# A change to a kernel

A Trainium2 kernel in Tile for eight cores. Each change is traced through the code before it is run; then its result is given, and at the end why.

## The inputs

From the reference program:

~~~python
D_MODEL = 2048
BATCH = 1
SEQ = 512
DEPTH = 1
CHUNK = 64
WINDOW = 128
WINDOW_CHUNKS = WINDOW // CHUNK
ROPE_THETA = 10000.0
EPS = 1e-6
Q_BLOCK = 128
MASK_VALUE = -1e30
A_HEADS = 16
A_KV_HEADS = 2
A_HEAD_DIM = 64
A_WIDTH = A_HEADS * A_HEAD_DIM
B_HEADS = 8
B_Q_LORA = 512
B_KV_LORA = 256
B_NOPE = 128
B_ROPE = 64
B_V = 128
B_WIDTH = B_HEADS * B_V
MIX_WIDTH = A_WIDTH + B_WIDTH
A_Q_COLS = A_WIDTH
A_K_COLS = A_KV_HEADS * A_HEAD_DIM
A_V_COLS = A_KV_HEADS * A_HEAD_DIM
A_G_COLS = A_WIDTH
B_CQ_COLS = B_Q_LORA
B_CKV_COLS = B_KV_LORA
B_KR_COLS = B_ROPE
B_G_COLS = B_WIDTH
IN_COLS = A_Q_COLS + A_K_COLS + A_V_COLS + A_G_COLS + B_CQ_COLS + B_CKV_COLS + B_KR_COLS + B_G_COLS
kernel_name = "hybrid_swa_sink_mla_gated_block"
_drawn_inputs = setup_float32
def setup_float32(seed: int = 0) -> dict:
    key = jax.random.key(0)
    ks = jax.random.split(key, 10)
    f32 = jnp.float32
    x = jax.random.normal(ks[0], (BATCH, SEQ, D_MODEL), f32)
    norm_in_w = 1.0 + 0.02 * jax.random.normal(ks[1], (D_MODEL,), f32)
    w_in = jax.random.normal(ks[2], (D_MODEL, IN_COLS), f32) * D_MODEL ** -0.5
    sinks_a = jax.random.normal(ks[3], (A_HEADS,), f32)
    q_a_norm_w = 1.0 + 0.02 * jax.random.normal(ks[4], (B_Q_LORA,), f32)
    w_q_b = jax.random.normal(ks[5], (B_Q_LORA, B_HEADS * (B_NOPE + B_ROPE)), f32) * B_Q_LORA ** -0.5
    kv_a_norm_w = 1.0 + 0.02 * jax.random.normal(ks[6], (B_KV_LORA,), f32)
    w_kv_b = jax.random.normal(ks[7], (B_KV_LORA, B_HEADS * (B_NOPE + B_V)), f32) * B_KV_LORA ** -0.5
    w_out = jax.random.normal(ks[8], (MIX_WIDTH, D_MODEL), f32) * MIX_WIDTH ** -0.5
    final_norm_w = 1.0 + 0.02 * jax.random.normal(ks[9], (D_MODEL,), f32)
    return {"x": x, "norm_in_w": norm_in_w, "w_in": w_in, "sinks_a": sinks_a,
            "q_a_norm_w": q_a_norm_w, "w_q_b": w_q_b, "kv_a_norm_w": kv_a_norm_w,
            "w_kv_b": w_kv_b, "w_out": w_out, "final_norm_w": final_norm_w}
def setup_float32(seed=0):
    import zlib
    import numpy as np
    out = dict(_drawn_inputs(seed))
    spreads = {}
    factors = {'norm_in_w': 8.0,
     'sinks_a': 8.0,
     'q_a_norm_w': 8.0,
     'kv_a_norm_w': 8.0,
     'final_norm_w': 2.786}
    for name, (base, spread) in spreads.items():
        noise = np.random.default_rng([zlib.crc32(name.encode()), seed]).standard_normal(out[name].shape)
        drawn = base * np.exp(spread * noise) if base else spread * noise
        out[name] = __import__('jax').numpy.asarray(drawn.astype(out[name].dtype))
    for name, factor in factors.items():
        out[name] = (out[name] * factor).astype(out[name].dtype)
    return out
def setup_inputs():
    return {k: jnp.asarray(v).astype(jnp.bfloat16) for k, v in setup_float32(0).items()}
~~~

## The kernel

This version passes the check below. Parts that the changes do not touch are left out, as marked.

~~~python
import numpy as np
import concourse.bass as bass
from concourse import mybir
from concourse.libnrt import PhysicalAddress
from concourse.replica_groups import get_dma_mask_from_physical, logical_to_physical_core_id
F32 = mybir.dt.float32
F16 = mybir.dt.float16
BF16 = mybir.dt.bfloat16
ALU = mybir.AluOpType
ACTF = mybir.ActivationFunctionType
AX = mybir.AxisListType
GROUPS = [list(range(8))]
EPS = 1e-6
S = 512
P = 128
ALL8 = ("core_a", "core_b", "hbm")
G4 = ("core_b", "hbm")
TILE_OF = {(0, 0): 0, (1, 0): 1, (1, 1): 2, (0, 1): 3}
SCHEDULE = """
selects stat1 lat_send0 diag1 rin_bc1 lat_sq0 lat_send1 lat_sq1 loads_a q_0 lsq_mm lsq_send loads_b exp_table
q_4 hn3 q_8 hk q_tab hn0 k_mm hn2 q_12 rq rk_dg vb_mm q_raw hn1 k_raw g2_0 vb_ev rk_mm q_cos q_rot k_rope
kn_mm rk_ev q_sin rqp q_bd g2_4 v_order kn_ev wqr_cp A0S A1S kr_mm A0M qr_mm kr_ev A1M va_mm A0X kr_rot g2_8
qr_ev kr_rope va_ev g2_12 loads_d A0N A1X qr_rot A0T qr_rope qn_mm kr_order1 g2_th A1N kr_order0 A0E g3_0
qn_ev g2_sil A0V B0S0 A0G B0S1 B1S1 B0M0 g3_4 B0M1 B0X0 B1M1 B0X1 A1T B1S0 A1E B0N0 g3_8 B0N1 B1X1 B1M0 B0T1
B0T0 B1N1 A1V B0E1 g3_12 B0E0 B1X0 A1G B1T1 B1N0 g3_th B0V0 B0V1 o1a B1E1 g3_sil B0G B1T0 o0a B1E0 sqrt_table
B1V0 B1V1 o2a B1G o0b o1b ys0 o2b ys1 o3a ys2 yr0 o3b yf0 yr1 ys3 yr2 yf1 yf2 yr3 yf3
"""
ON_POOL = ('hn1',)
ON_VECTOR = ('B0E0', 'B1E0', 'k_raw', 'qr_ev')
def input_shard_spec():
    return {
        "w_q_b": (None, G4),
        "w_kv_b": (None, G4),
        "w_out": (None, ALL8),
        "sinks_a": (G4,),
        "final_norm_w": (ALL8,),
    }
def _tables():
    pos = np.arange(S, dtype=np.float32)
    inv = (1.0 / (np.float32(10000.0) ** (np.arange(0, 64, 2, dtype=np.float32) / np.float32(64)))).astype(np.float32)
    ang = pos[:, None] * inv[None, :]
    cos = np.concatenate([np.cos(ang).T] * 4, 0)
    sin = np.concatenate([np.sin(ang).T] * 4, 0)
    rot = np.zeros((P, P), np.float32)
    for m in range(P):
        if m % 64 < 32:
            rot[m + 32, m] = -1.0
        else:
            rot[m - 32, m] = 1.0
    eye = np.eye(P, dtype=np.float32)
    small = np.concatenate([eye, 0.5 * eye, rot], 1)
    full = np.concatenate([cos, sin], 1)[0:32]
    mask = []
    for hf in range(2):
        toks = np.concatenate([np.arange(P) + P * hf, np.arange(P) + P * (3 - hf)])
        m = np.zeros((8, 3 * P), np.float32)
        for j in range(2):
            for q in range(P):
                m[toks[P * j + q] // 64, P * j + q] = 65504.0
        if hf == 0:
            m[0, 2 * P:] = 1.0
        mask.append(m)
    f = lambda a: np.ascontiguousarray(a).astype(np.float16)
    return f(small), f(full), f(np.concatenate(mask, 0))
def kernel(tc, ins, outs):
    with tc.sbuf_pool(name="sb", bufs=1) as sb, tc.psum_pool(name="ps", bufs=8) as pp, tc.manual_schedule():
        _body(tc, ins, outs, sb, pp)
def _body(tc, ins, outs, sb, pp):
    nc = tc.nc
    out = outs[0]
    x, w_in = ins["x"], ins["w_in"]
    names = ("small", "full", "mask")
    small_d, full_d, mask_d = [nc.inline_tensor(a, "tab_" + n) for a, n in zip(_tables(), names)]
    def bank(name):
        return pp.tile([P, 512], F32, name=name, tag="b")
    def st(shape, dt, name):
        return sb.tile(shape, dt, name=name)
    xs = st([P, 2, 2048], BF16, "xs")
    W = [st([P, 16, 256], BF16, f"w{i}") for i in range(4)]
    Wkr = st([P, 16, 64], BF16, "wkr")
    small = st([P, 3 * P], F16, "small")
    full32 = st([32, 1024], F16, "full32")
    full = st([P, 1024], F16, "full")
    maskL = st([8, 3 * P], F16, "maskL")
    nrm = st([16, P], BF16, "nrm")
    nrm2 = st([6, P], BF16, "nrm2")
    wqb = st([P, 4, 384], BF16, "wqb")
    wkvb = st([P, 2, 512], BF16, "wkvb")
    wout = st([P, 16, 256], BF16, "wout")
    xsl = st([P, 4, 256], BF16, "xsl")
    fwB = st([P, 256], BF16, "fwb")
    skb = st([P, 4], BF16, "skb")
    ident = small[:, 0:P]
    hident = small[:, P:2 * P]
    rotm = small[:, 2 * P:3 * P]
    ones16 = st([P, 256], F16, "ones16")
    nc.vector.memset(ones16[:], 1.0)
    nw = st([P, 24], F32, "nw")
    nc.vector.memset(nw[:], 1.0)
    act0 = st([P, 1], F32, "act0")
    nc.scalar.dma_start(out=small[:], in_=small_d[:, :])
    nc.scalar.activation(out=act0[:], in_=nw[:, 0:1], func=ACTF.Sqrt)
    nc.scalar.dma_start(out=nrm[:], in_=ins["norm_in_w"].rearrange("(k p) -> k p", p=P))
    nc.scalar.dma_start(out=full32[:], in_=full_d[:, :])
    r = nc.sync.partition_id()
    hf = nc.sync.snap(r // 4)
    g = nc.sync.snap(r % 4)
    tA = nc.sync.snap(hf * P)
    tB = nc.sync.snap(384 - hf * P)
    win_v = w_in.rearrange("(k p) c -> p k c", p=P)
    for j, off in enumerate((tA, tB)):
        for c in range(2):
            nc.sync.dma_start(out=xs[:, j, 1024 * c:1024 * c + 1024], in_=x[0, bass.ds(off, P), 1024 * c:1024 * c + 1024])
    lat_off = nc.sync.snap(g * 256 + 2304 - ((g + 1) // 4) * 2048, min_val=1024, max_val=2816)
    g256 = nc.sync.snap(g * 256)
    for c in range(4):
        nc.sync.dma_start(out=W[0][:, 4 * c:4 * c + 4, :], in_=win_v[:, 4 * c:4 * c + 4, bass.ds(lat_off, 256)])
    for c in range(2):
        nc.sync.dma_start(out=W[1][:, 8 * c:8 * c + 8, :], in_=win_v[:, 8 * c:8 * c + 8, bass.ds(g256, 256)])
    mhalf = st([P, 4], F32, "mhalf")
    nc.gpsimd.memset(mhalf[:], -0.5)
    pid_g = nc.gpsimd.partition_id()
    nc.gpsimd.dma_start(out=nrm2[0:4, :], in_=ins["q_a_norm_w"].rearrange("(k p) -> k p", p=P))
    nc.gpsimd.dma_start(out=nrm2[4:6, :], in_=ins["kv_a_norm_w"].rearrange("(k p) -> k p", p=P))
    nc.gpsimd.dma_start(out=maskL[:], in_=mask_d[bass.ds(nc.gpsimd.snap((pid_g // 4) * 8), 8), :])
    nc.gpsimd.dma_start(out=skb[:], in_=ins["sinks_a"][:].unsqueeze(0).broadcast_to([P, 4]))
    epsc = st([P, 1], F32, "epsc")
    nc.vector.memset(epsc[:], EPS)
    onesb = st([P, 1], BF16, "onesb")
    nc.vector.memset(onesb[:], 1.0)
    kbm = st([8, S], F32, "kbm")
    nc.vector.memset(kbm[:], -65504.0)
    qrM = [st([P, 256], F16, f"qrM{h}") for h in range(2)]
    kM = [st([P, S], F16, f"kM{h}") for h in range(2)]
    for h in range(2):
        other = slice(64 - 64 * h, P - 64 * h)
        nc.gpsimd.memset(qrM[h][other, :], 0.0)
        nc.gpsimd.memset(kM[h][other, :], 0.0)
    maskA = st([8, 64], BF16, "maskA")
    nc.vector.memset(maskA[:], -1e30)
    Qbd = st([P, 2, 4, P], F16, "Qbd")
    nc.vector.memset(Qbd[:], 0.0)
    ka = st([P, 64 + S], F16, "ka")
    kb = st([P, 64 + S], F16, "kb")
    kTw = [st([P, 192], F16, f"kTw{j}") for j in range(2)]
    nc.vector.memset(ka[:, 0:64], 0.0)
    nc.vector.memset(kb[:, 0:64], 0.0)
    vTp = st([P, 64 + S], F16, "vTp")
    nc.vector.memset(vTp[:, 0:64], 0.0)
    nc.gpsimd.affine_select(out=kM[1][0:8, :].rearrange("p (c k) -> p c k", k=64), in_=kbm[:].rearrange("p (c k) -> p c k", k=64),
                            pattern=[[1, 8], [0, 64]], compare_op=ALU.is_gt, fill=0.0, base=0, channel_multiplier=-1)
    nc.gpsimd.tensor_copy(out=kM[0][64:72, :], in_=kM[1][0:8, :])
    nc.gpsimd.tensor_copy(out=qrM[0][64:72, :], in_=maskL[:, 0:256])
    nc.gpsimd.tensor_copy(out=qrM[1][0:8, :], in_=maskL[:, 0:256])
    lat = st([P, 4, P], F16, "lat")
    latA = st([P, 8, 512], F16, "latA")
    lsq = st([P, 4], F32, "lsq")
    lsqA = st([P, 8, 4], F32, "lsqA")
    krs = st([P, 64], F16, "krs")
    krA = st([P, 8, 64], F16, "krA")
    mA = [st([P, 2, P], F16, f"mA{j}") for j in range(2)]
    mB = [st([P, 2, P], F16, f"mB{j}") for j in range(2)]
    mAA = [st([P, 8, 256], F16, f"mAA{j}") for j in range(2)]
    mBA = [st([P, 8, 256], F16, f"mBA{j}") for j in range(2)]
    yA = [st([P, 8, 258], BF16, f"yA{t}") for t in range(4)]
    with tc.collective(replica_groups=GROUPS, shared_outs=[latA[:, :, 0:256], latA[:, :, 256:512]] + [t[:] for t in [lsqA, krA] + mAA + mBA + yA], sems=20) as cc:
        sems = list(cc.sems)
        def bcast(dst, src):
            s = sems.pop(0)
            dst = dst if isinstance(dst, bass.AP) else dst[:]
            inc = cc.remote_dma_broadcast_einops(dst, src, remote_sem=s, repeat="R p f -> S p R f")
            cc.wait_inc(s, inc, acquire=[dst])
        def gather(dst):
            sem = sems.pop(0)
            read = {}
            for arm in tc.SwitchCoreId([mybir.EngineType.Pool], n=128):
                rank = arm.logical % 8
                chip = [logical_to_physical_core_id(arm.logical - rank + i) for i in range(8)]
                to = PhysicalAddress.from_phys(chip[0])
                masks = [get_dma_mask_from_physical(c, chip[0]) for c in chip]
                if rank == 0:
                    cc.wait_inc(sem, sum(m.bit_count() for m in masks[1:]), acquire=[dst[:, 1:8, :]])
                    continue
                n = masks[rank].bit_count()
                if n not in read:
                    read[n] = sems.pop(0)
                cc.remote_dma(dst[:, rank, :].bitcast(F32), dst[:, 0, :].bitcast(F32), remote_sem=sem, pid=to.pnc, routing_id=to.rid, dma_engine_mask=masks[rank], local_sem=read[n])
                cc.wait_inc(read[n], n, acquire_for_writing=[dst[:, 0, :]])
        pid = nc.partition_id()
        pids = [e.partition_id() for e in (nc.vector, nc.scalar, nc.sync)]
        hft = nc.tensor.snap(pid // 4)
        gt = nc.tensor.snap(pid % 4)
        gv = nc.vector.snap(pid % 4)
        woff = [nc.tensor.snap(hft * P), nc.tensor.snap(384 - hft * P)]
        woff2 = [nc.tensor.snap(hft * P + 64), nc.tensor.snap(448 - hft * P)]
        hfv = nc.vector.snap(pid // 4)
        wv = [nc.vector.snap(hfv * P), nc.vector.snap(384 - hfv * P)]
        warm = bank("warm")
        def keep_warm(n):
            for _ in range(n):
                nc.tensor.matmul(warm[:, 0:256], ones16[:, 0:P], ones16[:], start=True, stop=True)
        keep_warm(10)
        mine = st([P, 512], F16, "mine")
        rep = st([32, 4, 32], F16, "rep")
        nc.vector.tensor_copy(out=rep[:], in_=ident[0:32, 0:32].unsqueeze(1).broadcast_to([32, 4, 32]))
        def b2(ap):
            return ap.unsqueeze(1).broadcast_to([P, 2, 256])
# ... lines 208 to 216 left out
        def xsq(j, c, e):
            xv = xs[:, j, 512 * c:512 * c + 512]
            acc = ssq[:, j, c:c + 1]
            if e == "a":
                nc.scalar.activation(out=junk[e][:], in_=xv, func=ACTF.Square, accum_out=acc)
            else:
                nc.vector.scalar_tensor_tensor(out=junk[e][:], in0=xv, scalar=1.0, in1=xv, op0=ALU.mult, op1=ALU.mult, accum_out=acc)
        def xred(j):
            nc.vector.tensor_reduce(out=ms[:, j:j + 1], in_=ssq[:, j, :], axis=AX.X, op=ALU.add)
        def xsqrt(j):
            nc.scalar.activation(out=rin[:, j:j + 1], in_=ms[:, j:j + 1], func=ACTF.Sqrt, scale=1.0 / 2048, bias=epsc[:])
        def xdg(j):
            nc.vector.reciprocal(out=rin[:, j:j + 1], in_=rin[:, j:j + 1])
            nc.vector.tensor_scalar(out=dgx[:, j, :], in0=ident, scalar1=rin[:, j:j + 1], scalar2=None, op0=ALU.mult)
        tpx = {}
        def xtr(j, c2):
            for c in (2 * c2, 2 * c2 + 1):
                tpx[j, c] = tp = bank(f"tp{j}{c}")
                for k in range(4):
                    kt = 4 * c + k
                    nc.tensor.matmul(tp[:, P * k:P * k + P], xs[:, j, P * kt:P * kt + P], ident, start=True, stop=True)
        def xev(j, c, e):
            tp = tpx[j, c]
            if e == "v":
                nc.vector.tensor_tensor(out=hR[:, 4 * c:4 * c + 4, P * j:P * j + P], in0=tp[:].rearrange("p (k q) -> p k q", q=P),
                                        in1=nw[:, 4 * c:4 * c + 4].unsqueeze(2).broadcast_to([P, 4, P]), op=ALU.mult)
            else:
                for k in range(4):
                    kt = 4 * c + k
                    nc.scalar.mul(hR[:, kt, P * j:P * j + P], tp[:, P * k:P * k + P], nw[:, kt:kt + 1])
# ... lines 247 to 280 left out
        def latmm(j, c):
            for kt in range(4 * c, 4 * c + 4):
                for cb in range(2):
                    nc.tensor.matmul(lps[j][cb][:, 0:P], W[0][:, kt, P * cb:P * cb + P], hR[:, kt, P * j:P * j + P], start=kt == 0, stop=kt == 15)
        def rin_bc(j):
            js = slice(P * j, P * j + P)
            nc.tensor.matmul(rbp[:, js], ones16[:, 0:P], dgx[:, j, :], start=True, stop=True)
            nc.scalar.copy(out=rinB[:, js], in_=rbp[:, js])
# ... lines 289 to 302 left out
        T = {}
        steps = {}
        def step(f):
            steps[f.__name__] = f
            return f
        def nat(t):
            v = t.rearrange("p (t k) -> p t k", k=P)
            return v[:, 0:4:3, :], v[:, 1:3, :]
        def latk(gg, cb, f):
            return latA[:, 4 * f + gg, :].rearrange("p (j c t) -> p j c t", j=2, c=2)[:, :, cb, :]
        def ev(name, o, i):
            (nc.vector.tensor_copy if name in ON_VECTOR else nc.scalar.copy)(out=o, in_=i)
        sql = st([P, 2, 256], BF16, "sql")
        rk2 = st([P, 2], F32, "rk2")
        def lat_send(j):
            js = slice(P * j, P * j + P)
            for cb in range(2):
                nc.vector.scalar_tensor_tensor(out=lat[:, 2 * j + cb, :], in0=lps[j][cb][:, 0:P], scalar=lw[:, cb:cb + 1], in1=rinB[:, js], op0=ALU.mult, op1=ALU.mult)
            bcast(latA[:, :, 256 * j:256 * j + 256], lat[:, 2 * j:2 * j + 2, :].rearrange("p a b -> p (a b)"))
        def lat_sq(j):
            js = slice(P * j, P * j + P)
            for cb in range(2):
                nc.scalar.activation(out=sql[:, cb, js], in_=lps[j][cb][:, 0:P], func=ACTF.Square)
        for j in range(2):
            steps[f"lat_send{j}"] = lambda j=j: lat_send(j)
            steps[f"lat_sq{j}"] = lambda j=j: lat_sq(j)
        @step
        def stat1():
            xred(1)
            xsqrt(1)
        @step
        def diag1():
            xdg(1)
            nc.vector.tensor_tensor(out=rin2[:], in0=rin[:], in1=rin[:], op=ALU.mult)
        @step
        def rin_bc1():
            rin_bc(1)
        def normalise(c):
            kc = slice(4 * c, 4 * c + 4)
            if f"hn{c}" in ON_POOL:
                for k in range(4 * c, 4 * c + 4, 2):
                    nc.gpsimd.tensor_tensor(out=hT[:, k:k + 2, :], in0=hR[:, k:k + 2, :], in1=b2(rinB[:]), op=ALU.mult)
            else:
                nc.vector.tensor_tensor(out=hT[:, kc, :], in0=hR[:, kc, :], in1=rinB[:].unsqueeze(1).broadcast_to([P, 4, 256]), op=ALU.mult)
        for c in range(4):
            steps[f"hn{c}"] = lambda c=c: normalise(c)
        @step
        def lsq_mm():
            T["sps"] = sps = bank("sps")
            for j in range(2):
                for cb in range(2):
                    nc.tensor.matmul(sps[:, j:j + 1], sql[:, cb, P * j:P * j + P], onesb[:], start=cb == 0, stop=cb == 1)
        @step
        def lsq_send():
            sps = T["sps"]
            nc.vector.tensor_tensor(out=lsq[:, 0:2], in0=sps[:, 0:2], in1=rin2[:], op=ALU.mult)
            nc.scalar.activation(out=rk2[:], in_=lsq[:, 0:2], func=ACTF.Sqrt, scale=1.0 / 256, bias=epsc[:])
            nc.vector.reciprocal(out=lsq[:, 2:4], in_=rk2[:])
            bcast(lsqA, lsq[:])
        def wload(i, k0, k1, gate=None):
            base = {1: 0, 2: 1280, 3: 3136}[i]
            if gate is not None:
                nc.vector.tensor_copy(out=W[i][:, k0, 0:1], in_=gate)
            nc.sync.dma_start(out=W[i][:, k0:k1, :], in_=win_v[:, k0:k1, bass.ds(nc.sync.snap(g256 + base), 256)])
        @step
        def loads_a():
            nc.vector.tensor_copy(out=wkvb[:, 0, 0:1], in_=lat[:, 3, 0:1])
            nc.sync.dma_start(out=wkvb[:], in_=ins["w_kv_b"].rearrange("(k p) c -> p k c", p=P))
        @step
        def loads_b():
            wload(2, 0, 4, lsq[:, 2:3])
            for i in range(4):
                nc.sync.dma_start(out=full[32 * i:32 * i + 32, :], in_=full_d[:, :])
            wload(2, 4, 8)
            nc.sync.dma_start(out=Wkr[:], in_=win_v[:, :, 3072:3136])
            nc.sync.dma_start(out=wqb[:], in_=ins["w_q_b"].rearrange("(k p) c -> p k c", p=P))
            wload(2, 8, 16)
            wload(3, 0, 16)
        @step
        def loads_d():
            nc.vector.tensor_copy(out=xsl[0:64, 0, 0:1], in_=krs[0:64, 32:33])
            nc.sync.dma_start(out=xsl[:], in_=x[0].rearrange("(t p) c -> p t c", p=P)[:, :, bass.ds(nc.sync.snap(r * 256), 256)])
            nc.sync.dma_start(out=fwB[:], in_=ins["final_norm_w"][:].unsqueeze(0).broadcast_to([P, 256]))
            wout_v = ins["w_out"].rearrange("(k p) c -> p k c", p=P)
            for c in range(2):
                nc.sync.dma_start(out=wout[:, 8 * c:8 * c + 8, :], in_=wout_v[:, 8 * c:8 * c + 8, :])
        @step
        def exp_table():
            act1 = st([P, 1], F32, "act1")
            nc.scalar.activation(out=act1[:], in_=act0[:], func=ACTF.Exp)
        krw = st([64, 64], F16, "krw")
        kt1 = st([64, 64], F16, "kt1")
        kt2 = st([64, 64], F16, "kt2")
        g64 = nc.vector.snap(gv * 64)
        hK = st([P, 16, 64], F16, "hK")
        @step
        def hk():
            gp = nc.gpsimd.snap((pid % 4) * 64)
            for k in (0, 8):
                nc.gpsimd.tensor_tensor(out=hK[:, k:k + 8, :], in0=hR[:, k:k + 8, bass.ds(gp, 64)], in1=rinB[:, bass.ds(gp, 64)].unsqueeze(1).broadcast_to([P, 8, 64]), op=ALU.mult)
        @step
        def kr_mm():
            krp = bank("krp")
            for kt in range(16):
                nc.tensor.matmul(krp[0:64, 0:64], Wkr[:, kt, :], hK[:, kt, :], start=kt == 0, stop=kt == 15)
            T["krp"] = krp
        @step
        def kr_ev():
            ev("kr_ev", krw[:], T["krp"][0:64, 0:64])
        @step
        def kr_rot():
            T["krr"] = krr = bank("krr")
            nc.tensor.matmul(krr[0:64, 0:64], rotm[0:64, 0:64], krw[:], start=True, stop=True)
        @step
        def kr_rope():
            krr = T["krr"]
            nc.vector.tensor_tensor(out=kt1[:], in0=krw[:], in1=mine[0:64, 0:256][:, bass.ds(g64, 64)], op=ALU.mult)
            nc.vector.tensor_tensor(out=kt2[:], in0=krr[0:64, 0:64], in1=mine[0:64, 256:512][:, bass.ds(g64, 64)], op=ALU.mult)
            for h in range(2):
                nc.vector.tensor_tensor(out=krs[64 * h:64 * h + 64, :], in0=kt1[:], in1=kt2[:], op=ALU.add)
            bcast(krA, krs[:])
        def kr_order(h):
            pr = slice(64 * h, 64 * h + 64)
            v = kM[h][pr].rearrange("p (c k) -> p c k", k=64)
            nc.gpsimd.tensor_copy(out=v[:, 0:2, :], in_=krA[pr, 0:2, :])
            nc.gpsimd.tensor_copy(out=v[:, 2:6, :], in_=krA[pr, 4:8, :])
            nc.gpsimd.tensor_copy(out=v[:, 6:8, :], in_=krA[pr, 2:4, :])
        for h in range(2):
            steps[f"kr_order{h}"] = lambda h=h: kr_order(h)
        sel = st([P, 3, 2, 64], F16, "sel")
        sk4 = st([P, 2, 2], F32, "sk4")
        nsk4 = st([P, 2, 2], F32, "nsk4")
        def selm(i):
            return sel[:, i].rearrange("p a b -> p (a b)")
        @step
        def selects():
            kvo = nc.gpsimd.snap(((pid % 4) // 2) * 64)
            for i, (src, f) in enumerate(((ident, 0.125), (rotm, 0.125), (ident, 1.0))):
                for a in range(2):
                    nc.gpsimd.tensor_scalar(out=sel[:, i, a, :], in0=src[:, bass.ds(kvo, 64)], scalar1=f, scalar2=None, op0=ALU.mult)
            for h in range(2):
                pr = slice(64 * h, 64 * h + 64)
                sv = skb[pr, :].rearrange("p (a b) -> p b a", b=2)[:, h:h + 1, :].broadcast_to([64, 2, 2])
                nc.gpsimd.tensor_copy(out=sk4[pr], in_=sv)
                nc.gpsimd.tensor_scalar(out=nsk4[pr], in0=sv, scalar1=-1.0, scalar2=None, op0=ALU.mult)
        qraw = st([P, 2, 256], F16, "qraw")
        qt1 = st([P, 2, 256], F16, "qt1")
        qt2 = st([P, 2, 256], F16, "qt2")
        def qproj(k0):
            if k0 == 0:
                T["q"] = [bank("qps0"), bank("qps1")]
            for kt in range(k0, k0 + 4):
                for cb in range(2):
                    nc.tensor.matmul(T["q"][cb][:, 0:256], W[1][:, kt, P * cb:P * cb + P], hR[:, kt, :], start=kt == 0, stop=kt == 15)
        for k0 in range(0, 16, 4):
            steps[f"q_{k0}"] = lambda k0=k0: qproj(k0)
        mineR = st([P, 512], F16, "mineR")
        @step
        def q_tab():
            nc.vector.tensor_tensor(out=mineR[:].rearrange("p (a b) -> p a b", a=2), in0=mine[:].rearrange("p (a b) -> p a b", a=2), in1=b2(rinB[:]), op=ALU.mult)
        @step
        def q_raw():
            for cb in range(2):
                ev("q_raw", qraw[:, cb, :], T["q"][cb][:, 0:256])
        @step
        def q_cos():
            nc.vector.tensor_tensor(out=qt1[:], in0=qraw[:], in1=b2(mineR[:, 0:256]), op=ALU.mult)
        @step
        def q_rot():
            T["qrot"] = bank("qrot")
            nc.tensor.matmul(T["qrot"][:], rotm, qraw[:].rearrange("p a b -> p (a b)"), start=True, stop=True)
        @step
        def q_sin():
            nc.vector.tensor_tensor(out=qt2[:], in0=T["qrot"][:].rearrange("p (a b) -> p a b", a=2), in1=b2(mineR[:, 256:512]), op=ALU.mult)
        @step
        def q_bd():
            for h in range(2):
                pr = slice(64 * h, 64 * h + 64)
                nc.vector.tensor_tensor(out=Qbd[pr, :, :, 64 * h:64 * h + 64], in0=qt1[pr].rearrange("p a (c q) -> p a c q", q=64),
                                        in1=qt2[pr].rearrange("p a (c q) -> p a c q", q=64), op=ALU.add)
        k16 = st([P, 2, S], F16, "k16")
        VA = st([P, 4, P], F16, "VA")
        @step
        def v_order():
            for f in range(2):
                nc.gpsimd.tensor_copy(out=nat(vTp[:, 64:])[f], in_=latk(3, 1, f))
        @step
        def k_mm():
            T["k"] = [bank("kps"), bank("kps2")]
            for i in range(2):
                for f in range(2):
                    nc.tensor.matmul(nat(T["k"][i][:])[f], selm(i), latk(3, 0, f), start=True, stop=True)
        @step
        def k_raw():
            if "k_raw" in ON_VECTOR:
                nc.vector.tensor_tensor(out=ka[:, 64:], in0=T["k"][0][:], in1=full[:, 0:512], op=ALU.mult)
                nc.vector.tensor_tensor(out=kb[:, 64:], in0=T["k"][1][:], in1=full[:, 512:1024], op=ALU.mult)
                return
            for i in range(2):
                nc.scalar.copy(out=k16[:, i, :], in_=T["k"][i][:])
        @step
        def k_rope():
            if "k_raw" not in ON_VECTOR:
                nc.vector.tensor_tensor(out=ka[:, 64:], in0=k16[:, 0, :], in1=full[:, 0:512], op=ALU.mult)
                nc.vector.tensor_tensor(out=kb[:, 64:], in0=k16[:, 1, :], in1=full[:, 512:1024], op=ALU.mult)
            for j in range(2):
                nc.vector.tensor_tensor(out=kTw[j][:], in0=ka[:, bass.ds(wv[j], 192)], in1=kb[:, bass.ds(wv[j], 192)], op=ALU.add)
        @step
        def va_mm():
            T["va"] = vps = bank("vps")
            for j in range(2):
                for c in range(2):
                    nc.tensor.matmul(vps[:, P * (2 * j + c):P * (2 * j + c) + P], vTp[:, bass.ds((woff, woff2)[c][j], P)], selm(2), start=True, stop=True)
        @step
        def va_ev():
            ev("va_ev", VA[:], T["va"][:].rearrange("p (a b) -> p a b", a=4))
        rk = st([P, 4], F32, "rk")
# ... lines 520 to 523 left out
        @step
        def rk_dg():
            nc.vector.tensor_copy(out=rk[:, 0:4:3], in_=lsqA[:, 2, 2:4])
            nc.vector.tensor_copy(out=rk[:, 1:3], in_=lsqA[:, 6, 2:4])
            for t in range(4):
                nc.vector.tensor_scalar(out=dgk[:, t, :], in0=ident, scalar1=rk[:, t:t + 1], scalar2=None, op0=ALU.mult)
        @step
        def rk_mm():
            T["rk"] = bank("rkp")
            nc.tensor.matmul(T["rk"][:], ones16[:, 0:P], dgk[:].rearrange("p t k -> p (t k)"), start=True, stop=True)
        @step
        def rk_ev():
            ev("rk_ev", rkB[:], T["rk"][:])
        @step
        def rq():
            hf4 = nc.vector.snap(hfv * 4)
            nc.vector.tensor_copy(out=sq2[:], in_=lsqA[:, bass.ds(hf4, 2), 0:2])
            nc.vector.tensor_tensor(out=rqs[:], in0=sq2[:, 0, :], in1=sq2[:, 1, :], op=ALU.add)
            nc.vector.tensor_scalar(out=rqs[:], in0=rqs[:], scalar1=192.0 / 512, scalar2=192.0 * EPS, op0=ALU.mult, op1=ALU.add)
        @step
        def rqp():
            nc.gpsimd.tensor_tensor(out=rqs[:], in0=rqs[:], in1=mhalf[:, 0:2], op=ALU.pow)
        wkv_v = wkvb[:].rearrange("p k (h c) -> p k h c", h=2)
        wq_v = wqb[:].rearrange("p k (h c) -> p k h c", h=2)
        kn = st([P, 2, S], F16, "kn")
        VB = st([P, 4, 256], F16, "VB")
# ... lines 550 to 555 left out
        def cq(k):
            v = latA[:, bass.ds(slots[k // 2], 1), :].rearrange("p o (j c t) -> p (o j) c t", j=2, c=2)
            return v[:, :, k % 2, :]
        @step
        def kn_mm():
            T["kn"] = [bank("knp0"), bank("knp1")]
            for h in range(2):
                for f in range(2):
                    for k in range(2):
                        nc.tensor.matmul(nat(T["kn"][h][:])[f], wkvb[:, k, 256 * h:256 * h + P], latk(2, k, f), start=k == 0, stop=k == 1)
        @step
        def kn_ev():
            for h in range(2):
                nc.vector.tensor_tensor(out=kn[:, h, :], in0=T["kn"][h][:], in1=rkB[:], op=ALU.mult)
        @step
        def vb_mm():
            T["vb"] = [bank("vbp0"), bank("vbp1")]
            for f in range(2):
                for j in range(2):
                    for k in range(2):
                        nc.tensor.matmul(T["vb"][f][:, 256 * j:256 * j + 256], latk(2, k, f)[:, j, :], wkv_v[:, k, :, P:256], start=k == 0, stop=k == 1)
        @step
        def vb_ev():
            for f in range(2):
                for j in range(2):
                    t = TILE_OF[(f, j)]
                    v = T["vb"][f][:, 256 * j:256 * j + 256]
                    if "vb_ev" in ON_VECTOR:
                        nc.vector.tensor_scalar(out=VB[:, t, :], in0=v, scalar1=rk[:, t:t + 1], scalar2=None, op0=ALU.mult)
                    else:
                        nc.scalar.mul(VB[:, t, :], v, rk[:, t:t + 1])
        @step
        def wqr_cp():
            nc.gpsimd.tensor_copy(out=wqr[:].rearrange("p k (h c) -> p k h c", h=2), in_=wq_v[:, :, :, P:192])
        @step
        def qr_mm():
            T["qr"] = bank("qrp")
            for k in range(4):
                nc.tensor.matmul(T["qr"][:, 0:256], wqr[:, k, :], cq(k), start=k == 0, stop=k == 3)
        @step
        def qn_mm():
            T["qn"] = bank("qnp")
            for h in range(2):
                for k in range(4):
                    nc.tensor.matmul(T["qn"][:, 256 * h:256 * h + 256], wq_v[:, k, h, 0:P], cq(k), start=k == 0, stop=k == 3)
        @step
        def qr_ev():
            ev("qr_ev", qrw[:], T["qr"][:, 0:256])
        @step
        def qn_ev():
            ev("qn_ev", qn[:], T["qn"][:].rearrange("p (a b) -> p a b", a=2))
        @step
        def qr_rot():
            T["qrr"] = bank("qrr")
            nc.tensor.matmul(T["qrr"][:, 0:256], rotm, qrw[:], start=True, stop=True)
        @step
        def qr_rope():
            nc.vector.tensor_tensor(out=r1[:], in0=qrw[:], in1=mine[:, 0:256], op=ALU.mult)
            nc.vector.tensor_tensor(out=r2[:], in0=T["qrr"][:, 0:256], in1=mine[:, 256:512], op=ALU.mult)
            for h in range(2):
                pr = slice(64 * h, 64 * h + 64)
                nc.vector.tensor_tensor(out=qrM[h][pr, :], in0=r1[pr, :], in1=r2[pr, :], op=ALU.add)
        gps = {}
        th = {i: st([P, 2, 256], F16, f"th{i}") for i in (2, 3)}
        sil = {i: st([P, 2, 256], F16, f"sil{i}") for i in (2, 3)}
        def gate_mm(i, k0):
            if k0 == 0:
                gps[i] = [bank(f"gp{i}0"), bank(f"gp{i}1")]
            for kt in range(k0, k0 + 4):
                for cb in range(2):
                    nc.tensor.matmul(gps[i][cb][:, 0:256], W[i][:, kt, P * cb:P * cb + P], hT[:, kt, :], start=kt == 0, stop=kt == 15)
        def gate_th(i):
            for cb in range(2):
                nc.scalar.activation(out=th[i][:, cb, :], in_=gps[i][cb][:, 0:256], func=ACTF.Tanh, scale=0.5)
        def gate_sil(i):
            for cb in range(2):
                nc.vector.scalar_tensor_tensor(out=sil[i][:, cb, :], in0=th[i][:, cb, :], scalar=1.0, in1=gps[i][cb][:, 0:256], op0=ALU.add, op1=ALU.mult)
        for i in (2, 3):
            for k0 in (0, 4, 8, 12):
                steps[f"g{i}_{k0}"] = lambda i=i, k0=k0: gate_mm(i, k0)
            steps[f"g{i}_th"] = lambda i=i: gate_th(i)
            steps[f"g{i}_sil"] = lambda i=i: gate_sil(i)
        def attn_a(j):
            nm, l, es = [st([P, 4], F32, f"{n}A{j}") for n in ("nm", "l", "es")]
            lh = st([P, 4], F16, f"lhA{j}")
            pa, dg, pt = [st([P, 4, P], F16, f"{n}A{j}") for n in ("pa", "dg", "pt")]
            b = {}
            def S_():
                b["s"] = sp = bank(f"sA{j}")
                for c in range(2):
                    for hp in range(2):
                        u = 2 * c + hp
                        o = sp[:, P * u:P * u + P]
                        m = j == 0 and c == 0
                        nc.tensor.matmul(o, Qbd[:, hp, 2 * j + c, :], kTw[j][:, 64 * c:64 * c + P], start=True, stop=not m)
                        if m:
                            nc.tensor.matmul(o[:, 0:64], maskL[:, 2 * P:3 * P], maskA[:], start=False, stop=True)
            def M():
                nc.vector.tensor_reduce(out=nm[:], in_=b["s"][:].rearrange("p (c k) -> p c k", k=P), axis=AX.X, op=ALU.max, negate=True)
                nc.vector.tensor_tensor(out=nm[:], in0=nm[:], in1=nsk4[:].rearrange("p a b -> p (a b)"), op=ALU.min)
                nc.gpsimd.tensor_tensor(out=es[:], in0=nm[:], in1=sk4[:].rearrange("p a b -> p (a b)"), op=ALU.add)
            def X():
                for u in range(4):
                    nc.scalar.activation(out=pa[:, u, :], in_=b["s"][:, P * u:P * u + P], func=ACTF.Exp, bias=nm[:, u:u + 1], accum_out=l[:, u:u + 1])
                nc.scalar.activation(out=es[:], in_=es[:], func=ACTF.Exp)
            def N():
                nc.vector.tensor_tensor(out=l[:], in0=l[:], in1=es[:], op=ALU.add)
                with nc.allow_low_precision("normaliser of a 16-bit product"):
                    nc.vector.reciprocal(out=lh[:], in_=l[:])
                nc.vector.tensor_tensor(out=dg[:], in0=hident.unsqueeze(1).broadcast_to([P, 4, P]), in1=lh[:].unsqueeze(2).broadcast_to([P, 4, P]), op=ALU.mult)
            def T_():
                b["t"] = bank(f"ptA{j}")
                for u in range(4):
                    nc.tensor.matmul(b["t"][:, P * u:P * u + P], pa[:, u, :], dg[:, u, :], start=True, stop=True)
            def E():
                ev(f"A{j}E", pt[:], b["t"][:].rearrange("p (c k) -> p c k", k=P))
            def V():
                b["o"] = bank(f"oA{j}")
                for c in range(2):
                    nc.tensor.matmul(b["o"][:, 256 * c:256 * c + 256], VA[:, 2 * j + c, :], pt[:, 2 * c:2 * c + 2, :].rearrange("p a b -> p (a b)"), start=True, stop=True)
            def G():
                for h in range(2):
                    pr = slice(64 * h, 64 * h + 64)
                    nc.vector.tensor_tensor(
                        out=mA[j][pr].rearrange("p a (c q) -> p c a q", c=2),
                        in0=b["o"][pr].rearrange("p (c a k) -> p c a k", c=2, a=2)[:, :, :, 64 * h:64 * h + 64],
                        in1=sil[2][pr, :, P * j:P * j + P].rearrange("p a (c q) -> p c a q", c=2), op=ALU.mult)
                bcast(mAA[j], mA[j][:].rearrange("p a b -> p (a b)"))
            for n, f in (("S", S_), ("M", M), ("X", X), ("N", N), ("T", T_), ("E", E), ("V", V), ("G", G)):
                steps[f"A{j}{n}"] = f
        def attn_b(j):
            n = 256 * (j + 1)
# ... lines 688 to 693 left out
            def S_(h):
                b["s", h] = bank(f"sB{j}{h}")
                o = b["s", h][:, 0:n]
                nc.tensor.matmul(o, qn[:, h, qs], kn[:, h, 0:n], start=True, stop=False)
                nc.tensor.matmul(o, qrM[h][:, qs], kM[h][:, 0:n], start=False, stop=True)
            def M(h):
                nc.vector.tensor_reduce(out=nm[:, h:h + 1], in_=b["s", h][:, 0:n], axis=AX.X, op=ALU.max, negate=True)
                nc.vector.tensor_scalar(out=nm[:, h:h + 1], in0=nm[:, h:h + 1], scalar1=rqs[:, j:j + 1], scalar2=None, op0=ALU.mult)
            def X(h):
                nc.scalar.activation(out=pb[:, h, :], in_=b["s", h][:, 0:n], func=ACTF.Exp, bias=nm[:, h:h + 1], scale=rqs[:, j:j + 1], accum_out=l[:, h:h + 1])
            def N(h):
                nc.vector.reciprocal(out=l[:, h:h + 1], in_=l[:, h:h + 1])
                nc.vector.tensor_scalar(out=dg[:, h, :], in0=hident, scalar1=l[:, h:h + 1], scalar2=None, op0=ALU.mult)
            def T_(h):
                b["t", h] = bank(f"ptB{j}{h}")
                for k in range(nb):
                    nc.tensor.matmul(b["t", h][:, P * k:P * k + P], pb[:, h, P * k:P * k + P], dg[:, h, :], start=True, stop=True)
            def E(h):
                ev(f"B{j}E{h}", pt[:, h, :], b["t", h][:, 0:n])
            def V(h):
                if "o" not in b:
                    b["o"] = bank(f"oB{j}")
                for k in range(nb):
                    nc.tensor.matmul(b["o"][:, P * h:P * h + P], VB[:, k, P * h:P * h + P], pt[:, h, P * k:P * k + P], start=k == 0, stop=k == nb - 1)
            def G():
                nc.vector.tensor_tensor(out=mB[j][:], in0=b["o"][:, 0:256].rearrange("p (h q) -> p h q", h=2), in1=sil[3][:, :, qs], op=ALU.mult)
                bcast(mBA[j], mB[j][:].rearrange("p a b -> p (a b)"))
            for n_, f in (("S", S_), ("M", M), ("X", X), ("N", N), ("T", T_), ("E", E), ("V", V)):
                for h in range(2):
                    steps[f"B{j}{n_}{h}"] = lambda f=f, h=h: f(h)
            steps[f"B{j}G"] = G
        for j in range(2):
            attn_a(j)
            attn_b(j)
        @step
        def sqrt_table():
            act2 = st([P, 1], F32, "act2")
            nc.scalar.activation(out=act2[:], in_=epsc[:], func=ACTF.Sqrt)
        yp = {}
        def omm(t, half):
            f, j = {v: k for k, v in TILE_OF.items()}[t]
            if half == 0:
                yp[t] = bank(f"y{t}")
                nc.tensor.matmul(yp[t][:, 0:256], ident, xsl[:, t, :], start=True, stop=False)
            m = (mAA, mBA)[half][j]
            for gg in range(4):
                for a in range(2):
                    i = 8 * half + 2 * gg + a
                    nc.tensor.matmul(yp[t][:, 0:256], m[:, 4 * f + gg, P * a:P * a + P], wout[:, i, :], start=False, stop=i == 15)
        def ysend(t):
            jk = st([P, 256], BF16, f"jk{t}")
            nc.scalar.activation(out=jk[:], in_=yp[t][:, 0:256], func=ACTF.Square, accum_out=yA[t][:, 0, 256:258].bitcast(F32))
            nc.vector.tensor_tensor(out=yA[t][:, 0, 0:256], in0=yp[t][:, 0:256], in1=fwB[:], op=ALU.mult)
            gather(yA[t])
        def yfin(t):
            rs = st([P, 2], F32, f"rs{t}")
            sj = st([P, 8], F32, f"sj{t}")
            of = st([P, 8, 256], BF16, f"of{t}")
            with tc.If(pids[1] == 0):
                nc.scalar.activation(out=sj[:], in_=yA[t][:, :, 256:258].bitcast(F32).rearrange("p r o -> p (r o)"), func=ACTF.Copy, accum_out=rs[:, 0:1])
                nc.scalar.activation(out=rs[:, 1:2], in_=rs[:, 0:1], func=ACTF.Sqrt, scale=1.0 / 2048, bias=epsc[:])
            T["rs", t], T["of", t] = rs, of
        def yscale(t):
            rs, of = T["rs", t], T["of", t]
            parts = [slice(0, 8)] if sum(n.startswith("yf") for n in steps) > 0 else [slice(0, 4), slice(4, 8)]
            with tc.If(pids[0] == 0):
                nc.vector.reciprocal(out=rs[:, 1:2], in_=rs[:, 1:2])
                for c in parts:
                    nc.vector.tensor_scalar(out=of[:, c, :], in0=yA[t][:, c, 0:256], scalar1=rs[:, 1:2], scalar2=None, op0=ALU.mult)
            with tc.If(pids[2] == 0):
                for c in parts:
                    nc.sync.dma_start(out=out[0, P * t:P * t + P, 256 * c.start:256 * c.stop], in_=of[:, c, :].rearrange("p r c -> p (r c)"))
        for t in range(4):
            for half in range(2):
                steps[f"o{t}{'ab'[half]}"] = lambda t=t, half=half: omm(t, half)
            steps[f"ys{t}"] = lambda t=t: ysend(t)
            steps[f"yr{t}"] = lambda t=t: yfin(t)
            steps[f"yf{t}"] = lambda t=t: yscale(t)
        for n in SCHEDULE.split():
            steps.pop(n)()
        assert not steps, list(steps)
~~~

## The check

Each version is built for the chip and then run in the instruction-level simulator with its race detector on. The run must end, and the outputs must be finite and agree with the reference within bounds. A version can fail by a data race, a semaphore race, a deadlock, NaN or inf, wrong values, a read of memory that it has not written, or a refusal by the build. The simulator fills memory that was never written with NaN and refuses most reads of bytes that still belong to an earlier tile. Tile gives a tile its slot at its first write; tiles of one tag take their slots in the order in which the code first writes them, while other ready work may be reordered; a deadlock over slots is found when the kernel is built.

## Change 1, to the kernel above

~~~diff
--- before.py
+++ after.py
@@ -18,15 +18,16 @@
 TILE_OF = {(0, 0): 0, (1, 0): 1, (1, 1): 2, (0, 1): 3}
 SCHEDULE = """
 selects stat1 lat_send0 diag1 rin_bc1 lat_sq0 lat_send1 lat_sq1 loads_a q_0 lsq_mm lsq_send loads_b exp_table
-q_4 hn3 q_8 hk q_tab hn0 k_mm hn2 q_12 rq rk_dg vb_mm q_raw hn1 k_raw g2_0 vb_ev rk_mm q_cos q_rot k_rope
-kn_mm rk_ev q_sin rqp q_bd g2_4 v_order kn_ev wqr_cp A0S A1S kr_mm A0M qr_mm kr_ev A1M va_mm A0X kr_rot g2_8
-qr_ev kr_rope va_ev g2_12 loads_d A0N A1X qr_rot A0T qr_rope qn_mm kr_order1 g2_th A1N kr_order0 A0E g3_0
-qn_ev g2_sil A0V B0S0 A0G B0S1 B1S1 B0M0 g3_4 B0M1 B0X0 B1M1 B0X1 A1T B1S0 A1E B0N0 g3_8 B0N1 B1X1 B1M0 B0T1
-B0T0 B1N1 A1V B0E1 g3_12 B0E0 B1X0 A1G B1T1 B1N0 g3_th B0V0 B0V1 o1a B1E1 g3_sil B0G B1T0 o0a B1E0 sqrt_table
-B1V0 B1V1 o2a B1G o0b o1b ys0 o2b ys1 o3a ys2 yr0 o3b yf0 yr1 ys3 yr2 yf1 yf2 yr3 yf3
+q_4 q_tab q_8 hk hn0 hn2 k_mm hn3 q_12 k_raw rq rk_dg kn_mm q_raw hn1 q_cos q_rot rk_mm q_sin vb_mm rk_ev q_bd
+kr_mm vb_ev k_rope g2_0 v_order wqr_cp kn_ev kr_ev A0S rqp kr_rot qn_mm kr_rope A0M qr_mm g2_4 qr_ev loads_d
+qn_ev A0X kr_order1 qr_rot g2_8 qr_rope kr_order0 A1S A0N B0S1 B0S0 A1M A0T B1S1 B0M1 A1X B1S0 B0M0 g2_12 A0E
+B0X0 B1M0 va_mm g2_th g3_0 A1N va_ev B1X0 B0N0 g3_4 g2_sil B0X1 B1M1 A0V g3_8 A0G B1X1 g3_12 B0N1 B1N0 B1N1
+B0T1 B0T0 g3_th A1T B0E1 B1T1 B0E0 A1E B1T0 g3_sil B0V0 B1E1 B0V1 A1V B1E0 o0a B0G A1G sqrt_table B1V0 B1V1
+o1a B1G o0b o1b ya0 ys0 yq0 o3a ya1 ys1 yq1 o3b o2a ya3 yr0 ys3 yq3 yf0 o2b yr1 ya2 yf1 yq2 ys2 yr3 yf3 yr2
+yf2
 """
 ON_POOL = ('hn1',)
-ON_VECTOR = ('B0E0', 'B1E0', 'k_raw', 'qr_ev')
+ON_VECTOR = ('A0E', 'B0E0', 'B0E1', 'qn_ev')
 def input_shard_spec():
     return {
         "w_q_b": (None, G4),
@@ -53,15 +54,13 @@
     mask = []
     for hf in range(2):
         toks = np.concatenate([np.arange(P) + P * hf, np.arange(P) + P * (3 - hf)])
-        m = np.zeros((8, 3 * P), np.float32)
+        m = np.zeros((8, 2 * P), np.float32)
         for j in range(2):
             for q in range(P):
                 m[toks[P * j + q] // 64, P * j + q] = 65504.0
-        if hf == 0:
-            m[0, 2 * P:] = 1.0
         mask.append(m)
     f = lambda a: np.ascontiguousarray(a).astype(np.float16)
-    return f(small), f(full), f(np.concatenate(mask, 0))
+    return f(small), f(full), f(np.concatenate(mask, 0)), np.array([[-1e30], [0.0]], np.float32)
 def kernel(tc, ins, outs):
     with tc.sbuf_pool(name="sb", bufs=1) as sb, tc.psum_pool(name="ps", bufs=8) as pp, tc.manual_schedule():
         _body(tc, ins, outs, sb, pp)
@@ -69,8 +68,8 @@
     nc = tc.nc
     out = outs[0]
     x, w_in = ins["x"], ins["w_in"]
-    names = ("small", "full", "mask")
-    small_d, full_d, mask_d = [nc.inline_tensor(a, "tab_" + n) for a, n in zip(_tables(), names)]
+    names = ("small", "full", "mask", "pad")
+    small_d, full_d, mask_d, pad_d = [nc.inline_tensor(a, "tab_" + n) for a, n in zip(_tables(), names)]
     def bank(name):
         return pp.tile([P, 512], F32, name=name, tag="b")
     def st(shape, dt, name):
@@ -81,7 +80,8 @@
     small = st([P, 3 * P], F16, "small")
     full32 = st([32, 1024], F16, "full32")
     full = st([P, 1024], F16, "full")
-    maskL = st([8, 3 * P], F16, "maskL")
+    maskL = st([8, 2 * P], F16, "maskL")
+    padA = st([P, 1], F32, "padA")
     nrm = st([16, P], BF16, "nrm")
     nrm2 = st([6, P], BF16, "nrm2")
     wqb = st([P, 4, 384], BF16, "wqb")
@@ -123,6 +123,7 @@
     nc.gpsimd.dma_start(out=nrm2[0:4, :], in_=ins["q_a_norm_w"].rearrange("(k p) -> k p", p=P))
     nc.gpsimd.dma_start(out=nrm2[4:6, :], in_=ins["kv_a_norm_w"].rearrange("(k p) -> k p", p=P))
     nc.gpsimd.dma_start(out=maskL[:], in_=mask_d[bass.ds(nc.gpsimd.snap((pid_g // 4) * 8), 8), :])
+    nc.gpsimd.dma_start(out=padA[:], in_=pad_d[bass.ds(nc.gpsimd.snap(pid_g // 4), 1), :].broadcast_to([P, 1]))
     nc.gpsimd.dma_start(out=skb[:], in_=ins["sinks_a"][:].unsqueeze(0).broadcast_to([P, 4]))
     epsc = st([P, 1], F32, "epsc")
     nc.vector.memset(epsc[:], EPS)
@@ -136,8 +137,6 @@
         other = slice(64 - 64 * h, P - 64 * h)
         nc.gpsimd.memset(qrM[h][other, :], 0.0)
         nc.gpsimd.memset(kM[h][other, :], 0.0)
-    maskA = st([8, 64], BF16, "maskA")
-    nc.vector.memset(maskA[:], -1e30)
     Qbd = st([P, 2, 4, P], F16, "Qbd")
     nc.vector.memset(Qbd[:], 0.0)
     ka = st([P, 64 + S], F16, "ka")
@@ -150,8 +149,8 @@
     nc.gpsimd.affine_select(out=kM[1][0:8, :].rearrange("p (c k) -> p c k", k=64), in_=kbm[:].rearrange("p (c k) -> p c k", k=64),
                             pattern=[[1, 8], [0, 64]], compare_op=ALU.is_gt, fill=0.0, base=0, channel_multiplier=-1)
     nc.gpsimd.tensor_copy(out=kM[0][64:72, :], in_=kM[1][0:8, :])
-    nc.gpsimd.tensor_copy(out=qrM[0][64:72, :], in_=maskL[:, 0:256])
-    nc.gpsimd.tensor_copy(out=qrM[1][0:8, :], in_=maskL[:, 0:256])
+    nc.gpsimd.tensor_copy(out=qrM[0][64:72, :], in_=maskL[:])
+    nc.gpsimd.tensor_copy(out=qrM[1][0:8, :], in_=maskL[:])
     lat = st([P, 4, P], F16, "lat")
     latA = st([P, 8, 512], F16, "latA")
     lsq = st([P, 4], F32, "lsq")
@@ -359,10 +358,8 @@
             nc.scalar.activation(out=rk2[:], in_=lsq[:, 0:2], func=ACTF.Sqrt, scale=1.0 / 256, bias=epsc[:])
             nc.vector.reciprocal(out=lsq[:, 2:4], in_=rk2[:])
             bcast(lsqA, lsq[:])
-        def wload(i, k0, k1, gate=None):
+        def wload(i, k0, k1):
             base = {1: 0, 2: 1280, 3: 3136}[i]
-            if gate is not None:
-                nc.vector.tensor_copy(out=W[i][:, k0, 0:1], in_=gate)
             nc.sync.dma_start(out=W[i][:, k0:k1, :], in_=win_v[:, k0:k1, bass.ds(nc.sync.snap(g256 + base), 256)])
         @step
         def loads_a():
@@ -370,17 +367,19 @@
             nc.sync.dma_start(out=wkvb[:], in_=ins["w_kv_b"].rearrange("(k p) c -> p k c", p=P))
         @step
         def loads_b():
-            wload(2, 0, 4, lsq[:, 2:3])
+            nc.vector.tensor_copy(out=Wkr[:, 0, 0:1], in_=lsq[:, 2:3])
+            nc.sync.dma_start(out=Wkr[:], in_=win_v[:, :, 3072:3136])
+            wload(2, 0, 4)
             for i in range(4):
                 nc.sync.dma_start(out=full[32 * i:32 * i + 32, :], in_=full_d[:, :])
+            nc.sync.dma_start(out=wqb[:], in_=ins["w_q_b"].rearrange("(k p) c -> p k c", p=P))
             wload(2, 4, 8)
-            nc.sync.dma_start(out=Wkr[:], in_=win_v[:, :, 3072:3136])
-            nc.sync.dma_start(out=wqb[:], in_=ins["w_q_b"].rearrange("(k p) c -> p k c", p=P))
             wload(2, 8, 16)
-            wload(3, 0, 16)
         @step
         def loads_d():
-            nc.vector.tensor_copy(out=xsl[0:64, 0, 0:1], in_=krs[0:64, 32:33])
+            nc.vector.tensor_copy(out=W[3][0:64, 0, 0:1], in_=krs[0:64, 32:33])
+            wload(3, 0, 8)
+            wload(3, 8, 16)
             nc.sync.dma_start(out=xsl[:], in_=x[0].rearrange("(t p) c -> p t c", p=P)[:, :, bass.ds(nc.sync.snap(r * 256), 256)])
             nc.sync.dma_start(out=fwB[:], in_=ins["final_norm_w"][:].unsqueeze(0).broadcast_to([P, 256]))
             wout_v = ins["w_out"].rearrange("(k p) c -> p k c", p=P)
@@ -646,11 +645,11 @@
                     for hp in range(2):
                         u = 2 * c + hp
                         o = sp[:, P * u:P * u + P]
-                        m = j == 0 and c == 0
-                        nc.tensor.matmul(o, Qbd[:, hp, 2 * j + c, :], kTw[j][:, 64 * c:64 * c + P], start=True, stop=not m)
-                        if m:
-                            nc.tensor.matmul(o[:, 0:64], maskL[:, 2 * P:3 * P], maskA[:], start=False, stop=True)
+                        nc.tensor.matmul(o, Qbd[:, hp, 2 * j + c, :], kTw[j][:, 64 * c:64 * c + P], start=True, stop=True)
             def M():
+                if j == 0:
+                    pad = b["s"][:].rearrange("p (c k) -> p c k", k=P)[:, 0:2, 0:64]
+                    nc.vector.tensor_scalar(out=pad, in0=pad, scalar1=padA[:], scalar2=None, op0=ALU.add)
                 nc.vector.tensor_reduce(out=nm[:], in_=b["s"][:].rearrange("p (c k) -> p c k", k=P), axis=AX.X, op=ALU.max, negate=True)
                 nc.vector.tensor_tensor(out=nm[:], in0=nm[:], in1=nsk4[:].rearrange("p a b -> p (a b)"), op=ALU.min)
                 nc.gpsimd.tensor_tensor(out=es[:], in0=nm[:], in1=sk4[:].rearrange("p a b -> p (a b)"), op=ALU.add)
@@ -734,17 +733,26 @@
             f, j = {v: k for k, v in TILE_OF.items()}[t]
             if half == 0:
                 yp[t] = bank(f"y{t}")
-                nc.tensor.matmul(yp[t][:, 0:256], ident, xsl[:, t, :], start=True, stop=False)
             m = (mAA, mBA)[half][j]
             for gg in range(4):
                 for a in range(2):
                     i = 8 * half + 2 * gg + a
-                    nc.tensor.matmul(yp[t][:, 0:256], m[:, 4 * f + gg, P * a:P * a + P], wout[:, i, :], start=False, stop=i == 15)
+                    nc.tensor.matmul(yp[t][:, 0:256], m[:, 4 * f + gg, P * a:P * a + P], wout[:, i, :], start=i == 0, stop=i == 15)
+        def yadd(t):
+            T["y", t] = st([P, 256], F32, f"yt{t}")
+            nc.vector.tensor_tensor(out=T["y", t][:], in0=yp[t][:, 0:256], in1=xsl[:, t, :], op=ALU.add)
+        halves = []
+        def ysent(t):
+            halves.append(t)
+            if halves.count(t) == 2:
+                gather(yA[t])
+        def ysquare(t):
+            jk = st([P, 256], BF16, f"jk{t}")
+            nc.scalar.activation(out=jk[:], in_=T["y", t][:], func=ACTF.Square, accum_out=yA[t][:, 0, 256:258].bitcast(F32))
+            ysent(t)
         def ysend(t):
-            jk = st([P, 256], BF16, f"jk{t}")
-            nc.scalar.activation(out=jk[:], in_=yp[t][:, 0:256], func=ACTF.Square, accum_out=yA[t][:, 0, 256:258].bitcast(F32))
-            nc.vector.tensor_tensor(out=yA[t][:, 0, 0:256], in0=yp[t][:, 0:256], in1=fwB[:], op=ALU.mult)
-            gather(yA[t])
+            nc.vector.tensor_tensor(out=yA[t][:, 0, 0:256], in0=T["y", t][:], in1=fwB[:], op=ALU.mult)
+            ysent(t)
         def yfin(t):
             rs = st([P, 2], F32, f"rs{t}")
             sj = st([P, 8], F32, f"sj{t}")
@@ -766,6 +774,8 @@
         for t in range(4):
             for half in range(2):
                 steps[f"o{t}{'ab'[half]}"] = lambda t=t, half=half: omm(t, half)
+            steps[f"ya{t}"] = lambda t=t: yadd(t)
+            steps[f"yq{t}"] = lambda t=t: ysquare(t)
             steps[f"ys{t}"] = lambda t=t: ysend(t)
             steps[f"yr{t}"] = lambda t=t: yfin(t)
             steps[f"yf{t}"] = lambda t=t: yscale(t)
~~~

### Trace

1. The diff in order.
 - `SCHEDULE` is reordered and gains `ya*`, `yq*`; this moves the lives of PSUM tiles of tag "b".
 - `ON_VECTOR` becomes A0E, B0E0, B0E1, qn_ev.
 - `_tables` narrows the mask to 256 columns and adds a [2,1] fp32 table.
 - `maskL` becomes [8,256]; `padA` [P,1] fp32 is new, with a Pool DMA; `maskA` goes.
 - `qrM` copies take `maskL[:]`.
 - `wload` loses `gate`; `loads_b` gates on Wkr; `loads_d` takes W[3], gated by krs.
 - `S_` loses the mask matmul; `M` adds padA in PSUM.
 - `omm` loses the residual matmul; `yadd`, `ysent`, `ysquare` are new, and `ysend` is cut down.

2. Does every step run once, after its producers? `steps.pop(n)()` raises on a repeat and the assert catches a leftover.
 - Families: four hn, four q_k0, both gates with four mm plus th and sil, eight A steps per j, fifteen B steps per j, eight o steps, four each of ya, yq, ys, yr, yf. All appear once.
 - Front: `k_mm`, `k_raw`, later `k_rope` before `A0S`; all hn before `g2_0`; `rk_dg`, `rk_mm`, `rk_ev` before `kn_ev`; `rk_dg` before `vb_ev`; `rq` before `rqp` before B0M1.
 - Rope of B: `kr_mm kr_ev kr_rot kr_rope kr_order1 kr_order0` precede `B0S1 B0S0`; `qn_mm qn_ev` and `wqr_cp qr_mm qr_ev qr_rot qr_rope` do too.
 - Attention: `v_order va_mm va_ev` before `A0V`; `g2_12 g2_th g2_sil` before `A0G`; `g3_12 g3_th g3_sil` before `B0G`. A0G precedes o0a and o1a, B0G precedes o0b, A1G and B1G precede o3a and o3b, and ya3 follows o3b.
 No Python key is read early, and program order is a valid order for every dependence.

3. Do live tiles of tag "b" exceed eight?
 - `q_0` 2, sps to 3 and back to 2 at lsq_send. `k_mm` 4, `k_raw` 2, `kn_mm` 4, `q_raw` 2, `q_rot` 3, `rk_mm` 4, `q_sin` 3, `vb_mm` 5, `rk_ev` 4, `kr_mm` 5, `vb_ev` 3, `g2_0` 5, `kn_ev` 3, `kr_ev` 2.
 - `A0S` 3, `kr_rot` 4, `qn_mm` 5, `kr_rope` 4, `qr_mm` 5, `qr_ev` 4, `qn_ev` 3, `A0X` 2, `qr_rot` 3, `qr_rope` 2.
 - `A1S` 3, `B0S1` 4, `B0S0` 5, `A0T` 6, `B1S1` 7, `A1X` 6, `B1S0` 7, `A0E` 6, `B0X0` 5, `va_mm` 6, `g3_0` 8. The eight are gp20, gp21, sB01, sB11, sB10, vps, gp30, gp31.
 - `va_ev` 7, `B1X0` 6, `g2_sil` 4, `B0X1` 3, `A0V` 4, `A0G` 3, `B1X1` 2, then never above 5; the tail holds at most y0, y1, oB1 or y3, y2, y1.
 The peak is exactly eight. Would `warm` make nine? Its only printed use is `keep_warm`, called by no step, so its last access lies before the schedule (the lines between are partly left out). Every release at the peak comes from an instruction earlier in program order, so the wait graph has no cycle.

4. The pad. For hf 0 the row is -1e30, for hf 1 it is 0.0: `pad_d[bass.ds(nc.gpsimd.snap(pid_g // 4), 1), :]` takes row 0 for cores 0 to 3, row 1 for 4 to 7, inside [2,1]. The source broadcast repeats only a source, and both dtypes are fp32, so no cast.
 Formerly the columns were `o[:, 0:64]` for c=0, hp=0 and 1, at 0 to 63 and 128 to 191. Now `[:, 0:2, 0:64]` of p (c k) with k=128 gives blocks u=0 and u=1, the same columns on all partitions. j=1 and c=1 are untouched in both versions.
 Legal operand? The Trainium skill's PSUM page lets VectorE read and write PSUM with 4-byte dtypes and at most one tensor input from PSUM; the pointer scalar is in SBUF. It writes only what it read, element for element.

5. Does something access the sA0 bank beside that add? Four matmuls write it in `A0S`; M adds, then reduces, on Vector; `A0X` reads on Scalar. Tile tracks the write between reduce and add, and the Scalar read after it, by bank. The new write does not change written-bits, but no matmul accumulates in that bank afterwards: all four carry `start=True, stop=True`. Masked scores give exp of about -1e30, which is 0, and the remaining half row is real, so no row is empty.

6. Leftover users of removed things. `maskL[:, 2 * P:3 * P]` occurred only in `S_`, now gone; `maskL[:]` is [8,256], equal to `qrM` row widths of 256. `maskA` has no printed reader. `gate` was passed only by `loads_b`.

7. Loads. `Wkr[:, 0, 0:1]` is written from lsq (set in `lsq_send`, just before), then the DMA overwrites the whole tile; kr_mm reads later. W[2] chunks 0:4, 4:8, 8:16 cover sixteen. W[3] chunks 0:8 and 8:16 cover sixteen; its gate reads krs after `kr_rope`, and `g3_0` comes after `loads_d`. xsl is now first written by its DMA, before `ya0`. Each reader sees written bytes.

8. k path. With k_raw off Vector, `k16` is written for i=0,1 by Scalar and both are read in `k_rope`, guarded by the same name test. The extra fp16 rounding acts on values of order one after the 0.125 selection; range is no concern. The `ev` moves copy PSUM fp32 to fp16 on an engine that may read PSUM.

9. Output. `omm`: half 0, gg 0, a 0 gives i=0 with start True; i=7 and i=8 accumulate; i=15 stops. For t=2, o2a and o2b have only Scalar, Vector or SBUF work between them, and bank y2 gets no other start. yadd has one PSUM and one SBUF input and writes fp32 `yt{t}`, read by yq and ys after it. Residual is added once. SBUF grows by about 4 KiB for four tiles; the visible large tiles leave far more than that.

10. Does gather send a half-written row? For t=0: ys0 appends 0 (count 1), yq0 makes 2, then `gather(yA[t])`. For t=2, yq2 then ys2. So both the 256 columns and the bitcast sum precede the send in program order, and Tile orders the DMA after both writers. Gathers go 0, 1, 3, 2 on every core, so `sems.pop(0)` hands the same semaphore to the same t everywhere; eight broadcasts and four gathers use as many as before. A1G now follows B0G, again alike on all cores.

11. Could core 0 stall? Its Scalar waits at yr0 for gather 0, whose senders need only broadcasts, all issued before `ya0`. Other cores skip the If. yr3 and yr2 follow gathers 3 and 2. yf2 is last, so `parts` splits there, covering 0:4 and 4:8.

12. Weighing: attn_b is partly left out, but its tiles keep their printed use. No fault was met. The riskiest access is the in-place add on sA0, closed by `start=True, stop=True` on all four matmuls and Tile's bank ordering; the tightest count is eight banks at `g3_0`, closed by `B0X0` and `A0E` coming earlier. The forecast is a pass.

Verdict before the run: it passes the check (chance of passing: 88 in 100).

### Result

The version passed the check.

## Why change 1 passed

A near version read memory that it had not written, or went out of bounds:

~~~text
concourse.bass_interp.WorkerFailure: Worker process crashed during simulation: 2 (exit code 1), 4 (exit code 1), 5 (exit code 1), 6 (exit code 1), 7 (exit code 1), 8 (exit code 1)
Worker 2 raised RuntimeError: Attempt to read data for sbuf tensor yA0_193 (id: 56) accessed memory that's partially uninitialized
(The other workers' errors are in this exception's `raised`, and on stderr.)
~~~

From that version to this one:

~~~diff
--- before.py
+++ after.py
@@ -742,10 +742,16 @@
             T["y", t] = st([P, 256], F32, f"yt{t}")
             nc.vector.tensor_tensor(out=T["y", t][:], in0=yp[t][:, 0:256], in1=xsl[:, t, :], op=ALU.add)
+        halves = []
+        def ysent(t):
+            halves.append(t)
+            if halves.count(t) == 2:
+                gather(yA[t])
         def ysquare(t):
             jk = st([P, 256], BF16, f"jk{t}")
             nc.scalar.activation(out=jk[:], in_=T["y", t][:], func=ACTF.Square, accum_out=yA[t][:, 0, 256:258].bitcast(F32))
+            ysent(t)
         def ysend(t):
             nc.vector.tensor_tensor(out=yA[t][:, 0, 0:256], in0=T["y", t][:], in1=fwB[:], op=ALU.mult)
-            gather(yA[t])
+            ysent(t)
         def yfin(t):
             rs = st([P, 2], F32, f"rs{t}")
~~~

The place most easily broken is the send of a row with two writers. `ysend` writes `yA[t][:, 0, 0:256]` on Vector, and `ysquare` writes `yA[t][:, 0, 256:258].bitcast(F32)` on Scalar. `gather` then reads the whole row, `dst[:, 0, :].bitcast(F32)`.

The schedule orders the two differently: `ya0 ys0 yq0`, `ys1 yq1` and `ys3 yq3`, but `yq2 ys2`. In this version `ysent` counts calls, and `if halves.count(t) == 2:` puts `gather(yA[t])` after the second writer for every t. Tile's tracking then orders the remote DMA behind both writes.

The near version called `gather(yA[t])` inside `ysend`. For t=0 the code issued the read before `yq0` had written the last two columns, so the program held no earlier writer of those two columns for Tile to wait on. The message fits: it names `yA0_193` and says the memory is "partially uninitialized"; by the code 256 of the row's 258 columns were written. The reading instruction is not named, but the gather's source is the only read of `yA[0]` that the code issues before `yq0`: `yfin` and `yscale` come after it in the schedule and read on core 0 alone. The rule that unwritten bytes may as a rule not be read comes from the checker and the message. For t=2 that placement would have held (not run by itself).

On a chip. No chip run of this version is shown, and a pass in the simulator leaves that open.

The trace in hindsight. The forecast was right. Step 10 decided it: both writers precede `gather` for t=0 and t=2.

False in step 3: "y3, y2, y1" in the tail. `ya1` reads y1 before `o2a` opens y2, so the later pair is y3 and y2; the peak of eight stands.

Incomplete in step 9: "SBUF grows by about 4 KiB for four tiles". The `yt` tiles take 4 KiB, but the loss of `maskA` and the narrower `maskL` give back under 1 KiB. No space total was formed, so "far more than that" was unsupported.

The pass settles that the slots do not deadlock and that the tiles fit. Attn_b and the last use of `warm` rested partly on left-out lines.

To carry over. When one step that wrote a whole buffer and sent it is split into separately scheduled writers, check for each index in the schedule that the send is issued after the last of them.
